# A change to a kernel

A Trainium2 kernel in raw Bass for eight cores. Each change is traced through the code before it is run; then its result is given, and at the end why.

## The inputs

From the reference program:

~~~python
D_MODEL = 2048
BATCH = 1
SEQ = 512
DEPTH = 1
GRID_W = 64
CTX_LEN = 256
EPS = 1e-6
NEG_INF = -1e30
NA_HEADS = 16
NA_HEAD_DIM = 64
NA_WIDTH = NA_HEADS * NA_HEAD_DIM
NA_WIN_H = 8
NA_WIN_W = 16
NA_QBLOCK_W = 16
NA_BAND_W = NA_QBLOCK_W + NA_WIN_W
NA_SCALE = NA_HEAD_DIM ** -0.5
MLA_HEADS = 8
MLA_NOPE_DIM = 128
MLA_ROPE_DIM = 64
MLA_V_DIM = 128
MLA_WIDTH = MLA_HEADS * MLA_V_DIM
MLA_Q_RANK = 768
MLA_KV_RANK = 512
MLA_Q_BLOCK = 128
MLA_SCALE = (MLA_NOPE_DIM + MLA_ROPE_DIM) ** -0.5
ROPE_THETA = 10000.0
PEER_HEADS = 8
PEER_N_KEYS = 128
PEER_N_EXPERTS = PEER_N_KEYS * PEER_N_KEYS
PEER_KEY_DIM = 256
PEER_TOPK = 16
PEER_TOKEN_BLOCK = 128
IN_SPLITS = (NA_WIDTH, NA_WIDTH, NA_WIDTH, MLA_Q_RANK, MLA_KV_RANK, MLA_ROPE_DIM, D_MODEL, D_MODEL)
IN_COLS = sum(IN_SPLITS)
kernel_name = 'hybrid_natten_mla_peer_dit_block'
_drawn_inputs = setup_inputs
def setup_inputs(seed: int = 0) -> dict:
    key = jax.random.key(seed)
    ks = jax.random.split(key, 24)
    f32 = jnp.float32
    L = DEPTH
    def nrm(k, shape, scale):
        return jax.random.normal(k, shape, f32) * scale
    def gain(k, shape):
        return 1.0 + 0.1 * jax.random.normal(k, shape, f32)
    return {
        'x': nrm(ks[0], (BATCH, SEQ, D_MODEL), 1.0),
        'c': nrm(ks[1], (BATCH, D_MODEL), 1.0),
        'ctx': nrm(ks[2], (BATCH, CTX_LEN, D_MODEL), 1.0),
        'c_ctx': nrm(ks[3], (D_MODEL,), 1.0),
        'w_ada': nrm(ks[4], (L, D_MODEL, 6 * D_MODEL), 0.5 * D_MODEL ** -0.5),
        'b_ada': nrm(ks[5], (L, 6 * D_MODEL), 0.01),
        'g_pre_mix': gain(ks[6], (L, D_MODEL)),
        'g_post_mix': gain(ks[7], (L, D_MODEL)),
        'g_pre_ffn': gain(ks[8], (L, D_MODEL)),
        'g_post_ffn': gain(ks[9], (L, D_MODEL)),
        'w_in': nrm(ks[10], (L, D_MODEL, IN_COLS), D_MODEL ** -0.5),
        'na_rpb': nrm(ks[11], (L, NA_HEADS, 2 * NA_WIN_H - 1, 2 * NA_WIN_W - 1), 0.1),
        'mla_g_q': gain(ks[12], (L, MLA_Q_RANK)),
        'mla_w_q_b': nrm(ks[13], (L, MLA_Q_RANK, MLA_HEADS * (MLA_NOPE_DIM + MLA_ROPE_DIM)), MLA_Q_RANK ** -0.5),
        'mla_g_kv': gain(ks[14], (L, MLA_KV_RANK)),
        'mla_w_kv_b': nrm(ks[15], (L, MLA_KV_RANK, MLA_HEADS * (MLA_NOPE_DIM + MLA_V_DIM)), MLA_KV_RANK ** -0.5),
        'w_branch_a': nrm(ks[16], (L, NA_WIDTH, D_MODEL), NA_WIDTH ** -0.5),
        'w_branch_b': nrm(ks[17], (L, MLA_WIDTH, D_MODEL), MLA_WIDTH ** -0.5),
        'w_out': nrm(ks[18], (L, D_MODEL, D_MODEL), D_MODEL ** -0.5),
        'peer_w_query': nrm(ks[19], (L, D_MODEL, PEER_HEADS * PEER_KEY_DIM), D_MODEL ** -0.5),
        'peer_subkeys': nrm(ks[20], (L, PEER_HEADS, 2, PEER_N_KEYS, PEER_KEY_DIM // 2), (PEER_KEY_DIM // 2) ** -0.5),
        'peer_u': nrm(ks[21], (L, PEER_N_EXPERTS, D_MODEL), D_MODEL ** -0.5),
        'peer_v': nrm(ks[22], (L, PEER_N_EXPERTS, D_MODEL), (PEER_HEADS * PEER_TOPK) ** -0.5),
    }
def setup_inputs(seed=0):
    import zlib
    import numpy as np
    out = dict(_drawn_inputs(seed))
    spreads = {}
    factors = {}
    for name, (base, spread) in spreads.items():
        noise = np.random.default_rng([zlib.crc32(name.encode()), seed]).standard_normal(out[name].shape)
        drawn = base * np.exp(spread * noise) if base else spread * noise
        out[name] = jnp.asarray(drawn.astype(out[name].dtype))
    for name, factor in factors.items():
        out[name] = (out[name] * factor).astype(out[name].dtype)
    return out
~~~

## The kernel

This version passes the check below. Parts that the changes do not touch are left out, as marked.

~~~python
import numpy as np
import concourse.bass as bass
from concourse import mybir
F32 = mybir.dt.float32
F32R = mybir.dt.float32r
U32 = mybir.dt.uint32
ALU = mybir.AluOpType
ACT = mybir.ActivationFunctionType
AX = mybir.AxisListType
NCORES = 8
P = 128
D = 2048
KD = D // P
OWN = 64
ROWS, GRID_W = 8, 64
COLS = GRID_W // NCORES
BAND = 24 * ROWS
CTX = 256
NKV = BAND + CTX
T = 512
TC = T + CTX
NCH = TC // P
EPS = 1e-6
MLA_SCALE = float((128 + 64) ** -0.5)
NA_SCALE = 0.125
RANK = 512
NRC = RANK // P
QRANK = 768
PAIRS = 8
MPAIRS = 4
NEXP = 16384
# ... lines 32 to 35 left out
RING = 16384
W_SEMS = 12
MOD_GROUPS = 4
FILL = [("ada2", u) for u in range(ADA2)] + [("gt2_dve", u) for u in range(GT2_DVE)]
SIZE = {"ada1": 2048, "ckv": 1024, "kpe": 1024, "ka": 2048, "va": 2048, "qa": 2048, "cq": 1536, "gate": 2048,
# ... lines 41 to 44 left out
    def take(name, *ids):
        units.extend((name, i) for i in ids)
    def filler(n):
        units.extend(next(fill) for _ in range(n))
# ... lines 49 to 108 left out
NA_GATES = dict(zip((0, 2, 3, 4, 5, 6, 7, 8), range(8, 24, 2)))
ML_UNITS = [("gate", 24), ("gate", 26), ("gate", 28), ("gate", 30), ("wa", 0), ("wa", 2)]
UNITS = unit_order()
AT = {u: n for n, u in enumerate(UNITS)}
PE_UNITS = [u for u in UNITS if u not in FILL]
PE_AT = {u: n for n, u in enumerate(PE_UNITS)}
def ring_places():
    at, places, pe_free, fill_free = 0, [], [], []
    for n, (name, _) in enumerate(UNITS):
        size = SIZE[name]
        if at + size > RING:
            at = 0
        under = [UNITS[m] for m in range(n) if places[m] < at + size and at < places[m] + SIZE[UNITS[m][0]]]
        under += UNITS[max(n - W_SEMS, 0):max(n - W_SEMS + 1, 0)]
        pe_free.append(max([PE_AT[u] + 1 for u in under if u in PE_AT], default=0))
        fill_free.append(max([FILL.index(u) + 1 for u in under if u not in PE_AT], default=0))
        places.append(at)
        at += size
    return places, pe_free, fill_free
PLACE, PE_FREE, FILL_FREE = ring_places()
FILL_BY_GROUP = (0, 0, 3, 3)
FILL_CKV = 10
FILL_KPE = 3
FILL_KPT = 10
FILL_CQ = 18
N_VEC = 58
VEC_B, VEC_PRE, VEC_GQ, VEC_GKV = 0, 32, 48, 54
U_SLOTS = V_SLOTS = 7
GT2_AT = 8
BATCH = 2
BC_SLOTS = 2
K_BANKS = (7, 0)
GATE_BANKS = (7, 4, 7, 4)
ABS_BANKS = (0, 6, 3, 5)
BRANCH_BANKS = ((4, 1), (0, 7))
def build(nc, a):
    m = {}
    def region(at, *spec):
        for name, shape, dt in spec:
            n = (4 * int(np.prod(shape[1:])) + 31) // 32 * 32
            m[name] = nc.alloc_sbuf_tensor_at(name, shape, dt, offset=at)
            at += n
        assert at <= nc.sbuf_usable_end, (spec[0][0], at, nc.sbuf_usable_end)
        return at
    fixed = region(16512,
                   ("ident", [P, P], F32), ("ones", [P, P], F32), ("halves", [P, P], F32),
                   ("iota", [P, 16], F32), ("vecs", [P, N_VEC], F32), ("cvec", [P, 2 * KD], F32), ("csig", [P, 2 * KD], F32),
                   ("csilu", [P, 2 * KD + 32], F32), ("c1", [P, KD], F32), ("mod1", [P, 32, 2], F32), ("scale1", [P, KD, 2], F32),
                   ("eps", [P, 1], F32), ("ckv_ss", [P, 8], F32), ("ckv_root", [P, 8], F32), ("ckv_rs", [P, 8], F32),
                   ("ss", [P, 8], F32), ("root", [P, 8], F32), ("rs", [P, 8], F32),
                   ("nmax", [P, 16], F32), ("nraw", [P, 4], F32), ("rsum", [P, 16], F32), ("rinv", [P, 16], F32),
                   ("own_rope", [P, 2, 32], F32), ("swap", [P, P], F32),
# ... lines 161 to 179 left out
    region(kv_at, ("q_abs", [P, MPAIRS, NRC, P], F32), ("ml_p", [P, 2, TC], F32), ("ml_pT", [P, 2, NCH, P], F32),
           ("olat", [P, 2, NRC, P], F32))
    row_at = region(vec_at, ("g1", [P, 2, 512], F32), ("scale2", [P, 2, 512], F32), ("gate2", [P, 2, 512], F32),
                    ("xo", [P, 2, 512], F32), ("shift2", [P, 2, 512], F32))
    sel_at = region(row_at, ("gt2_rows", [P, 512], F32))
# ... lines 185 to 203 left out
    N_EARLY = 4
# ... lines 205 to 209 left out
    M = type("M", (), m)
    ps = nc.alloc_psum_tensor("ps", [P, 8, 512], F32)
# ... lines 212 to 218 left out
    (c_ld, const_ld, kt_ld, acc_zero, acc_ld, fill_used, na_ld, c_stage_ld, subk_ld, out_st) = (sem(n) for n in (
        "c_loaded", "consts_loaded", "key_tables_loaded", "sums_cleared", "sums_seeded", "filler_added",
        "na_inputs_loaded", "late_inputs_loaded", "subkeys_loaded", "out_stored"))
# ... lines 222 to 234 left out
    (bm_ok, na_s, na_add, na_max, na_exp, na_rinv, na_p, na_t, na_pT, na_pv, na_o, abs_mm, abs_ok, ml_s, ml_raw, ml_max, ml_exp,
     ml_rinv, ml_p, ml_t, ml_pT, ml_pv, ml_olat, ob_ok) = (sem(n) for n in (
# ... lines 237 to 239 left out
         "ml_latent_copied", "ml_out"))
    (y_part, y_ok, y_t, yT_ok, z_sq, zn_ok, x1_ok, x1_sq, h2_ok, h2n_ok, h2_hi_ok, h2_lo_ok, h2_t, h2T_ok, gt2_rows_ok, gt2_mm, gate2_ok) = (
        sem(n) for n in ("branches_gated", "y_ready", "y_transposed", "yT_ready", "z_squares", "z_normed", "x1_ready",
                         "x1_squares", "h2_ready", "h2_normed", "h2_hi_ready", "h2_lo_ready", "h2_transposed", "h2T_ready", "gate2_rows", "gate2_spread", "gate2_ready"))
    (q_ok, pq_t, qT_ok, sc_mm, sc_ok, tk, te_ok, tex_ok, sel_ok, sel_t, idx_ok, gateT_ok, wz_zero, ident_r_ok, bc, dot_ok,
     dsum_ok, gelu_ok, wz_ok, pv_ok, f_sq, f_n, out_ok) = (sem(n) for n in (
         "query_copied", "query_transposed", "queryT_ready", "key_scores", "key_scores_copied", "topk_step", "top_scores_ready",
         "top_exp_ready", "choice_ready", "choice_transposed", "expert_rows_ready", "expert_gates_ready", "weights_cleared",
         "ident_r_ready", "h2_rows_spread", "dots_ready", "dots_added", "gelu_ready", "weights_ready", "rows_added", "ffn_squares",
         "ffn_normed", "out_ready"))
    def done(unit, i):
        return PE_AT[unit, i] + 1
    half = lambda h: slice(OWN * h, OWN * h + OWN)
    def parts(k):
        return (M.x_kv[:, k, 0:BAND], 0), (M.x_kv[:, k, BAND:NKV], 1), (M.x_rest[:, k, :], 0)
    with nc.Block() as block:
        @block.sync
        def _(sp):
            sp.dma_start(M.cvec[:, :], a["cvec"]).then_inc(c_ld, 16)
            for g in range(MOD_GROUPS):
                ks = slice(4 * g, 4 * g + 4)
                sp.dma_start(M.x_kv[:, ks, :], a["x_kvT"][:, ks, :]).then_inc(x_ld[g], 16)
                sp.dma_start(M.x_rest[:, ks, :], a["x_restT"][:, ks, :]).then_inc(x_ld[g], 16)
            for n, (name, i) in enumerate(UNITS):
                if PE_FREE[n]:
                    sp.wait_ge(unit_done, PE_FREE[n])
                if FILL_FREE[n]:
                    sp.wait_ge(fill_used, FILL_FREE[n])
                sp.dma_start(M.w[:, PLACE[n]:PLACE[n] + SIZE[name]], a[name][i]).then_inc(w_ld[n % W_SEMS], 16)
                if (name, i) == ("wa", 0):
                    sp.wait_ge(na_pv, PAIRS)
                    for t in ("g1", "scale2", "gate2", "xo"):
                        sp.dma_start(m[t][:, :, :], a[t]).then_inc(c_stage_ld, 16)
                    sp.dma_start(M.gt2_rows[:, :], a["b_gt2"]).then_inc(c_stage_ld, 16)
                if (name, i) == ("wa", 7):
                    sp.wait_ge(ml_pv, MPAIRS)
                    sp.dma_start(M.subk[:, :, :], a["subk"]).then_inc(subk_ld, 16)
            sp.wait_ge(out_ok, 1)
            sp.dma_start(a["out"], M.out[:, :, :]).then_inc(out_st, 16)
            sp.wait_ge(out_st, 16)
        @block.gpsimd
        def _(pool):
            pool.memset(M.acc[:, :, :], 0.0).then_inc(acc_zero, 1)
            pool.wait_ge(acc_zero, 1)
            pool.memset(M.kpe[:, :], 0.0).then_inc(kpe_zero, 1)
            pool.dma_start(M.acc[0:1, 0:3, :].rearrange("p s n -> p (s n)"), a["b_ada2"]).then_inc(acc_ld, 16)
            def gather(t, slots, ld, src):
                pool.indirect_dma_start(slots[t % len(slots)][:, :], None, a[src],
                                        bass.IndirectOffsetOnAxis(ap=M.idx[:, t:t + 1], axis=0)
                                        ).then_inc(ld[t % len(slots)], 16)
            pool.wait_ge(idx_ok, 1)
            for t in range(OWN + 2):
                if t == N_EARLY:
                    pool.wait_ge(unit_done, done("gt2", GT2_UNITS - 1))
                if t < OWN:
                    if t >= U_SLOTS:
                        pool.wait_ge(dot_ok, 2 * (t - U_SLOTS) + 2)
                    gather(t, u_slot, u_ld, "peer_u")
                if t >= 2:
                    if t - 2 >= V_SLOTS:
                        pool.wait_ge(pv_ok, t - 2 - V_SLOTS + 1)
                    gather(t - 2, v_slot, v_ld, "peer_v")
        @block.scalar
        def _(act):
            for name in ("ones", "ident", "vecs", "halves", "iota", "own_rope", "swap"):
                act.dma_start(m[name][:], a[name]).then_inc(const_ld, 16)
            for name in ("key_cos", "key_sin"):
# ... lines 307 to 309 left out
            for k in range(KD):
                if k % 4 == 0:
                    act.wait_ge(x_ld[k // 4], 32)
                if k >= 2:
                    act.wait_ge(sq_sum, k)
                act.activation(M.sq[:, k % 2, 0:NKV], M.x_kv[:, k, :], ACT.Square)
                act.activation(M.sq[:, k % 2, NKV:TC], M.x_rest[:, k, :], ACT.Square).then_inc(sq_ok, 1)
            act.wait_ge(ss_ok, 1)
            act.wait_ge(eps_ok, 1)
            act.activation(M.xroot[:, :], psf[:, 1024:1024 + TC], ACT.Sqrt, bias=M.eps[:, 0:1], scale=1.0 / D).then_inc(xroot_ok, 1)
            for g in range(MOD_GROUPS):
                act.wait_ge(unit_done, done("ada1", 8 * g + 7))
# ... lines 322 to 332 left out
            for c in range(NCH):
                act.activation(M.ckv_tok[:, c, :], ps[:, c, :], ACT.Square, accum_out=M.ckv_ss[:, c:c + 1]).then_inc(ckv_sq, 1)
            act.wait_ge(ckv_sq, NCH)
            act.activation(M.ckv_root[:, 0:NCH], M.ckv_ss[:, 0:NCH], ACT.Sqrt, bias=M.eps[:, 0:1], scale=1.0 / RANK
# ... lines 337 to 340 left out
            def k_copy(b):
                act.wait_ge(unit_done, done("ka", b))
                act.activation(M.kT[:, b, :], ps[:, K_BANKS[b % 2], 0:NKV], ACT.Copy).then_inc(k_ok, 1)
            def ckvT_copy(r):
                act.wait_ge(ckv_t, r + 1)
                b = 1 + 2 * (r % 2)
                act.activation(M.ckvT[:, r, :], psf[:, 512 * b:512 * b + TC], ACT.Copy,
                               scale=M.vecs[:, VEC_GKV + r:VEC_GKV + r + 1]).then_inc(ckvT_ok, 1)
# ... lines 349 to 360 left out
            def v_copy(g):
                act.wait_ge(unit_done, done("va", 4 * g + 3))
                act.activation(M.val[:, :, 512 * g:512 * g + 512], ps[:, 1:4, :], ACT.Copy)
                act.activation(M.val_end[:, g, :], ps[:, 4, 0:256], ACT.Copy).then_inc(v_ok, 1)
# ... lines 365 to 374 left out
            act.wait_ge(unit_done, done("cq", 7))
            act.activation(M.cqn[:, :], ps[:, 6, 0:384], ACT.Square, accum_out=M.ss[:, 0:1]).then_inc(cq_sq, 1)
            act.wait_ge(ssum_mm, 1)
            act.activation(M.root[:, 0:1], ps[:, 5, 0:1], ACT.Sqrt, bias=M.eps[:, 0:1], scale=1.0 / QRANK).then_inc(root_ok, 1)
            act.wait_ge(rs_ok, 1)
            act.activation(M.cqn[:, :], ps[:, 6, 0:384], ACT.Copy, scale=M.rs[:, 0:1]).then_inc(cqn_ok, 1)
            act.wait_ge(cq_t, 1)
            for c in range(6):
# ... lines 383 to 388 left out
            def gate_copy(b):
                act.wait_ge(unit_done, done("gate", 8 * b + 7))
                act.activation(M.sg[:, b // 2, b % 2, :], ps[:, GATE_BANKS[b], :], ACT.Copy).then_inc(gate_ok, 1)
# ... lines 392 to 396 left out
            def na_exp_(s):
                act.wait_ge(na_max, s + 1)
                act.activation(M.na_p[:, s % 2, :], ps[:, 6 * (s % 2), 0:NKV], ACT.Exp, bias=M.nmax[:, s:s + 1],
                               accum_out=M.rsum[:, s:s + 1]).then_inc(na_exp, 1)
            def na_pT_(s):
                act.wait_ge(na_t, s + 1)
                b = 3 + 2 * (s % 2)
                act.activation(M.na_pT[:, s % 2, 0:3, :], ps[:, b, 0:384].rearrange("p (c n) -> p c n", n=P), ACT.Copy)
                act.activation(M.na_pT[half(s % 4 // 2), s % 2, 3, :], ps[half(s % 4 // 2), b, 384:512], ACT.Copy).then_inc(na_pT, 1)
# ... lines 406 to 423 left out
            for s in range(MPAIRS + 3):
                if s == 4:
                    gate_copy(3)
                if s < MPAIRS:
# ... lines 428 to 430 left out
                    act.activation(M.ml_p[:, s % 2, :], psf[:, 1024 * (s % 2) + 64:1024 * (s % 2) + 64 + TC], ACT.Exp,
                                   bias=M.nmax[:, 8 + s:9 + s], scale=MLA_SCALE, accum_out=M.rsum[:, 8 + s:9 + s]).then_inc(ml_exp, 1)
                if 1 <= s <= MPAIRS:
                    act.wait_ge(ml_t, s)
# ... lines 435 to 444 left out
            act.wait_ge(unit_done, done("wo", 15))
            act.activation(M.zn[:, :, :], ps[:, 2:4, :], ACT.Square, accum_out=M.ss[:, 1:2]).then_inc(z_sq, 1)
            act.wait_ge(ssum_mm, 2)
            act.activation(M.root[:, 1:2], ps[:, 0, 0:1], ACT.Sqrt, bias=M.eps[:, 0:1], scale=1.0 / D).then_inc(root_ok, 1)
            act.wait_ge(x1_ok, 1)
            act.activation(M.h2[:, :, :], M.x1[:, :, :], ACT.Square, accum_out=M.ss[:, 2:3]).then_inc(x1_sq, 1)
            act.wait_ge(ssum_mm, 3)
            act.activation(M.root[:, 2:3], ps[:, 1, 0:1], ACT.Sqrt, bias=M.eps[:, 0:1], scale=1.0 / D).then_inc(root_ok, 1)
            for j in range(2):
                act.wait_ge(h2_t, j + 1)
                for h in range(2):
                    last = act.activation(M.h2T[:, 8 * j + 4 * h:8 * j + 4 * h + 4, :],
                                          ps[:, 4 + j, :].rearrange("p (c h t) -> p h c t", h=2, t=OWN)[:, h], ACT.Copy)
                last.then_inc(h2T_ok, 1)
            act.activation(M.h2_hi[:, :, :], M.h2[:, :, :], ACT.Copy).then_inc(h2_hi_ok, 1)
            act.activation(M.ident_r[:, :], M.ident[:, :], ACT.Copy).then_inc(ident_r_ok, 1)
            for j in range(2):
                act.wait_ge(unit_done, done("wq", 8 * j + 7))
                act.activation(M.q_sb[:, j, :], ps[:, 6 + j, :], ACT.Copy).then_inc(q_ok, 1)
                act.wait_ge(pq_t, j + 1)
                act.activation(M.qT[:, 4 * j:4 * j + 4, :], ps[:, 2 + j, :].rearrange("p (c n) -> p c n", n=P), ACT.Copy
                               ).then_inc(qT_ok, 1)
                act.wait_ge(sc_mm, j + 1)
                act.activation(M.sc[:, 4 * j:4 * j + 4, :], ps[:, j, :].rearrange("p (c n) -> p c n", n=P), ACT.Copy
                               ).then_inc(sc_ok, 1)
            act.wait_ge(te_ok, 2)
            act.activation(M.tex[:, :, :], M.te[:, :, :], ACT.Exp).then_inc(tex_ok, 1)
            for b in range(OWN // BATCH):
                act.wait_ge(dsum_ok, b + 1)
                ts = slice(BATCH * b, BATCH * b + BATCH)
                act.activation(M.eact[:, ts], M.dsum[:, ts], ACT.Gelu).then_inc(gelu_ok, 1)
            act.wait_ge(pv_ok, OWN)
            act.activation(M.zn[:, :, :], ps[:, 0:2, :], ACT.Square, accum_out=M.ss[:, 3:4]).then_inc(f_sq, 1)
            act.wait_ge(ssum_mm, 4)
            act.activation(M.root[:, 3:4], ps[:, 2, 0:1], ACT.Sqrt, bias=M.eps[:, 0:1], scale=1.0 / D).then_inc(root_ok, 1)
        @block.vector
        def _(dve):
            dve.memset(M.eps[:, :], EPS).then_inc(eps_ok, 1)
            dve.memset(M.csilu[:, 2 * KD:], 0.0).then_inc(csilu_ok, 1)
            dve.wait_ge(csig_ok, 1)
            dve.tensor_tensor(M.csilu[:, 0:2 * KD], M.cvec[:, :], M.csig[:, :], ALU.mult).then_inc(csilu_ok, 1)
            dve.wait_ge(csilu_ok, 2)
            dve.tensor_copy(M.c1[:, :], M.csilu[:, 0:2 * KD].rearrange("p (k c) -> p k c", c=2)[:, :, 0]).then_inc(csilu_ok, 1)
            dve.memset(M.xsum[:, :], 0.0).then_inc(sq_sum, 1)
            for k in range(KD):
                dve.wait_ge(sq_ok, k + 1)
                dve.wait_ge(sq_sum, k + 1)
                dve.tensor_tensor(M.xsum[:, :], M.xsum[:, :], M.sq[:, k % 2, :], ALU.add).then_inc(sq_sum, 1)
            dve.wait_ge(xroot_ok, 1)
            dve.reciprocal(M.xrs[:, :], M.xroot[:, :]).then_inc(xrs_ok, 1)
            dve.wait_ge(xrs_ok, 1)
            taken = [0]
            def fill(n):
                for u in range(taken[0], taken[0] + n):
                    at, (k, section) = AT[FILL[u]], (u % KD, u // KD)
                    dve.wait_ge(w_ld[at % W_SEMS], 16 * (at // W_SEMS + 1))
                    if u:
                        dve.wait_ge(fill_used, u)
                    dve.scalar_tensor_tensor(M.acc[:, section, :], M.w[:, PLACE[at]:PLACE[at] + D], M.c1[:, k:k + 1],
                                             M.acc[:, section, :], ALU.mult, ALU.add).then_inc(fill_used, 1)
                taken[0] += n
            def x_normed(k0, k1):
                for k in range(k0, k1):
                    dve.tensor_tensor(M.x_kv[:, k, :], M.x_kv[:, k, :], M.xrs[:, 0:NKV], ALU.mult)
                    dve.tensor_tensor(M.x_rest[:, k, :], M.x_rest[:, k, :], M.xrs[:, NKV:TC], ALU.mult).then_inc(xn_ok, 1)
            dve.wait_ge(const_ld, 16 * 7)
            dve.wait_ge(csilu_ok, 3)
            dve.wait_ge(acc_ld, 16)
            x_normed(0, 12)
            for g in range(MOD_GROUPS):
                ks = slice(4 * g, 4 * g + 4)
                if g == 1:
                    x_normed(12, KD)
# ... lines 518 to 520 left out
                for t in range(2):
                    kt = slice(KD * t + 4 * g, KD * t + 4 * g + 4)
                    dve.tensor_tensor(M.mod1[:, kt, :].rearrange("p (j n) c -> p j n c", n=2),
                                      ps[:, 6, 0:256].rearrange("p (n t j r) -> p t j n r", n=2, t=2, j=2)[:, t, :, :, 0:2],
                                      M.vecs[:, VEC_B + KD * t + 4 * g:VEC_B + KD * t + 4 * g + 4].rearrange("p (j n) -> p j n", n=2)
                                      .unsqueeze(3).to_broadcast([P, 2, 2, 2]), ALU.add).then_inc(mod1_ok, 1)
                dve.wait_ge(mod1_ok, 2 * g + 2)
                dve.scalar_tensor_tensor(M.scale1[:, ks, :], M.mod1[:, KD + 4 * g:KD + 4 * g + 4, :], 1.0,
                                         M.vecs[:, VEC_PRE + 4 * g:VEC_PRE + 4 * g + 4].unsqueeze(2).to_broadcast([P, 4, 2]),
                                         ALU.add, ALU.mult).then_inc(scale1_ok, 1)
                dve.wait_ge(scale1_ok, g + 1)
                for k in (4 * g, 4 * g + 2):
# ... lines 533 to 543 left out
            def rope(out, src, tmp, cos, sin, mul, mul_n, ok):
                x1, x2 = src[:, :, 0:32], src[:, :, 32:64]
                dve.tensor_tensor(tmp[0], x2, sin, ALU.mult)
                dve.tensor_tensor(tmp[1], x1, sin, ALU.mult)
                dve.tensor_tensor(out[:, :, 0:32], x1, cos, ALU.mult)
                dve.tensor_tensor(out[:, :, 32:64], x2, cos, ALU.mult).then_inc(mul, 1)
                dve.wait_ge(mul, mul_n)
                dve.tensor_tensor(out[:, :, 0:32], out[:, :, 0:32], tmp[0], ALU.subtract)
                dve.tensor_tensor(out[:, :, 32:64], out[:, :, 32:64], tmp[1], ALU.add).then_inc(ok, 1)
            dve.wait_ge(unit_done, done("kpe", 0))
            dve.wait_ge(kpe_zero, 1)
# ... lines 555 to 561 left out
            dve.wait_ge(kp_t, 1)
            dve.tensor_tensor(M.kpe_s[:, :], ps[:, 6, 0:NKV], M.key_sin[:, :], ALU.mult).then_inc(kp_mul, 1)
            dve.wait_ge(kp_mul, 1)
            dve.tensor_tensor(M.kpT[:, :], M.kpT[:, :], M.kpe_s[:, :], ALU.add).then_inc(kpT_ok, 1)
            dve.wait_ge(na_ld, 32)
            dve.tensor_tensor(M.bias[:, :, :], M.bias[:, :, :], M.mask[:, :].unsqueeze(1).to_broadcast([P, PAIRS, BAND]),
                              ALU.add).then_inc(bm_ok, 1)
            fill(FILL_CQ)
            dve.wait_ge(root_ok, 1)
            dve.reciprocal(M.rs[:, 0:1], M.root[:, 0:1]).then_inc(rs_ok, 1)
            fill(ADA2 + GT2_EARLY - taken[0])
            dve.wait_ge(unit_done, done("qb", 5))
# ... lines 574 to 577 left out
            def softmax_norm(p, exp, n, col, rinv, probs):
                dve.wait_ge(exp, n)
                dve.reciprocal(M.rinv[:, col:col + 1], M.rsum[:, col:col + 1]).then_inc(rinv, 1)
                dve.wait_ge(rinv, n)
                dve.tensor_scalar(p, p, M.rinv[:, col:col + 1], None, ALU.mult).then_inc(probs, 1)
            dve.wait_ge(bm_ok, 1)
            for s in range(PAIRS + 2):
                if s < PAIRS:
                    b = 6 * (s % 2)
                    dve.wait_ge(na_s, s + 1)
                    dve.tensor_tensor(ps[:, b, 0:BAND], ps[:, b, 0:BAND], M.bias[:, s, :], ALU.add).then_inc(na_add, 1)
                    dve.wait_ge(na_add, s + 1)
                    dve.tensor_reduce(M.nmax[:, s:s + 1], ps[:, b, 0:NKV], AX.X, ALU.max, negate=True).then_inc(na_max, 1)
# ... lines 591 to 596 left out
            for s in range(MPAIRS + 3):
                if s < MPAIRS:
# ... lines 599 to 601 left out
                    dve.wait_ge(ml_raw, s + 1)
                    dve.tensor_scalar(M.nmax[:, 8 + s:9 + s], M.nraw[:, s:s + 1], MLA_SCALE, None, ALU.mult).then_inc(ml_max, 1)
                    softmax_norm(M.ml_p[:, s % 2, :], ml_exp, s + 1, 8 + s, ml_rinv, ml_p)
                if 2 <= s < MPAIRS + 2:
# ... lines 606 to 616 left out
            dve.wait_ge(conv_mm, 1)
            dve.tensor_tensor(M.g1[:, :, :], ps[:, 2:4, :], M.g1[:, :, :], ALU.mult).then_inc(conv_ok, 1)
            dve.wait_ge(conv_mm, 2)
            dve.tensor_copy(M.shift2[:, :, :], ps[:, 5:7, :]).then_inc(conv_ok, 1)
            dve.wait_ge(sig_ok, 1)
            for j in range(2):
                dve.wait_ge(unit_done, done("wb", 4 * j + 3))
                for i in range(2):
                    dve.tensor_tensor(M.sg[:, i, j, :], M.sg[:, i, j, :], ps[:, BRANCH_BANKS[j][i], :], ALU.mult).then_inc(y_part, 1)
                dve.wait_ge(y_part, 2 * j + 2)
                dve.tensor_tensor(M.y[:, j, :], M.sg[:, 0, j, :], M.sg[:, 1, j, :], ALU.add).then_inc(y_ok, 1)
                if j == 0:
                    dve.wait_ge(conv_mm, 3)
                    dve.scalar_tensor_tensor(M.scale2[:, :, :], ps[:, 2:4, :], 1.0, M.scale2[:, :, :], ALU.add, ALU.mult
                                             ).then_inc(conv_ok, 1)
            dve.wait_ge(root_ok, 2)
            dve.reciprocal(M.rs[:, 1:2], M.root[:, 1:2]).then_inc(rs_ok, 1)
            dve.wait_ge(rs_ok, 2)
            dve.wait_ge(conv_ok, 3)
            dve.scalar_tensor_tensor(M.zn[:, :, :], ps[:, 2:4, :], M.rs[:, 1:2], M.g1[:, :, :], ALU.mult, ALU.mult).then_inc(zn_ok, 1)
            dve.wait_ge(zn_ok, 1)
            dve.tensor_tensor(M.x1[:, :, :], M.xo[:, :, :], M.zn[:, :, :], ALU.add).then_inc(x1_ok, 1)
            dve.wait_ge(root_ok, 3)
            dve.reciprocal(M.rs[:, 2:3], M.root[:, 2:3]).then_inc(rs_ok, 1)
            dve.wait_ge(rs_ok, 3)
            dve.scalar_tensor_tensor(M.h2[:, :, :], M.x1[:, :, :], M.rs[:, 2:3], M.scale2[:, :, :], ALU.mult, ALU.mult).then_inc(h2n_ok, 1)
            dve.wait_ge(h2n_ok, 1)
            dve.tensor_tensor(M.h2[:, :, :], M.h2[:, :, :], M.shift2[:, :, :], ALU.add).then_inc(h2_ok, 1)
            dve.wait_ge(h2_hi_ok, 1)
            dve.tensor_tensor(M.h2_lo[:, :, :], M.h2[:, :, :], M.h2_hi[:, :, :].bitcast(F32), ALU.subtract).then_inc(h2_lo_ok, 1)
            step = [0]
            def did(ins):
                ins.then_inc(tk, 1)
                step[0] += 1
            def after():
                dve.wait_ge(tk, step[0])
            def top16(vals, idx, src, tmp, groups):
                for g in range(groups):
# ... lines 655 to 666 left out
            for j in range(2):
                dve.wait_ge(sc_ok, j + 1)
                top16(M.topv, M.topi, M.sc[:, 4 * j:4 * j + 4, :], M.cand2, 4)
                did(dve.tensor_copy(M.topf[:, :, :], M.topi[:, :, :]))
                halves = M.topv[:, :, :].rearrange("p (q s) n -> p q s n", s=2)
                did(dve.tensor_tensor(M.cand[:, :, :].rearrange("p q (x y) -> p q x y", y=16),
                                      halves[:, :, 0, :].unsqueeze(3).to_broadcast([P, 2, 16, 16]),
                                      halves[:, :, 1, :].unsqueeze(2).to_broadcast([P, 2, 16, 16]), ALU.add))
                after()
                top16(M.tv, M.tpos, M.cand, M.cand3, 2)
# ... lines 677 to 687 left out
                for q in range(2):
                    did(dve.tensor_tensor(M.eqk[:, q], M.eq[:, q],
                                          M.topf[:, 2 * q:2 * q + 2, :].unsqueeze(2).to_broadcast([P, 2, 16, 16]), ALU.mult))
                after()
                did(dve.tensor_reduce(M.pick[:, :, :, :], M.eqk[:, :, :, :, :], AX.X, ALU.add))
                after()
                did(dve.scalar_tensor_tensor(M.sel_i[:, 2 * j:2 * j + 2, :], M.pick[:, :, 0, :], float(P), M.pick[:, :, 1, :],
                                             ALU.mult, ALU.add))
                after()
            dve.sem_inc(sel_ok, 1)
            dve.wait_ge(sel_t, 1)
            for i in range(2):
                last = dve.tensor_copy(M.idx[half(i), :], ps[half(i), 4 + 2 * i, 0:OWN])
            last.then_inc(idx_ok, 1)
            dve.wait_ge(tex_ok, 1)
            did(dve.tensor_reduce(M.tsum[:, :], M.tex[:, :, :], AX.X, ALU.add))
            after()
            did(dve.reciprocal(M.tinv[:, :], M.tsum[:, :]))
            after()
            dve.tensor_tensor(M.sel_g[:, :, :], M.tex[:, :, :], M.tinv[:, :].unsqueeze(2).to_broadcast([P, 4, 16]), ALU.mult
                              ).then_inc(sel_ok, 1)
            dve.wait_ge(sel_t, 2)
            for i in range(2):
                last = dve.tensor_copy(M.gateT[half(i), :], ps[half(i), 5 + 2 * i, 0:OWN])
            last.then_inc(gateT_ok, 1)
            dve.memset(M.wz[:, :, :], 0.0).then_inc(wz_zero, 1)
            def weigh(b):
                ts = slice(BATCH * b, BATCH * b + BATCH)
                dve.wait_ge(gelu_ok, b + 1)
                diagonal = M.wz[:, :, :].rearrange("p t s -> p (t s)")[:, BATCH * b * (OWN + 1):(BATCH * (b + 1) - 1) * (OWN + 1) + 1:OWN + 1]
                dve.tensor_tensor(diagonal, M.eact[:, ts], M.gateT[:, ts], ALU.mult).then_inc(wz_ok, 1)
            dve.wait_ge(gateT_ok, 1)
            dve.wait_ge(wz_zero, 1)
            for t in range(OWN):
                dve.wait_ge(u_ld[t % U_SLOTS], 16 * (t // U_SLOTS + 1))
                for j in range(2):
                    n = 2 * t + j
                    dve.wait_ge(bc, n + 1)
                    b = 4 + 2 * (n % BC_SLOTS)
                    rows = u_slot[t % U_SLOTS][:, 1024 * j:1024 * j + 1024]
                    dve.scalar_tensor_tensor(rows, rows, 1.0, psf[:, 512 * b:512 * b + 1024], ALU.mult, ALU.mult,
                                             accum_out=M.dots[:, t, j:j + 1]).then_inc(dot_ok, 1)
                if t % BATCH == BATCH - 1:
                    dve.wait_ge(dot_ok, 2 * t + 2)
                    ts = slice(t - BATCH + 1, t + 1)
                    dve.tensor_tensor(M.dsum[:, ts], M.dots[:, ts, 0], M.dots[:, ts, 1], ALU.add).then_inc(dsum_ok, 1)
                if t % BATCH == 0 and t:
                    weigh(t // BATCH - 1)
                if t == GT2_AT:
                    dve.wait_ge(unit_done, done("gt2", GT2_UNITS - 1))
                    for q in range(4):
                        r = slice(32 * q, 32 * q + 1)
                        last = dve.tensor_tensor(M.gt2_rows[r, :], M.gt2_rows[r, :], ps[r, 3, :], ALU.add)
                    last.then_inc(gt2_rows_ok, 1)
                if t in (GT2_AT + 4, GT2_AT + 8):
                    j = (t - GT2_AT) // 4 - 1
                    dve.wait_ge(gt2_mm, j + 1)
                    dve.tensor_tensor(M.gate2[:, j, :], ps[:, 2 + j, :], M.gate2[:, j, :], ALU.mult).then_inc(gate2_ok, 1)
            weigh(OWN // BATCH - 1)
            dve.wait_ge(root_ok, 4)
            dve.reciprocal(M.rs[:, 3:4], M.root[:, 3:4]).then_inc(rs_ok, 1)
            dve.wait_ge(rs_ok, 4)
            dve.wait_ge(gate2_ok, 2)
            dve.scalar_tensor_tensor(M.zn[:, :, :], ps[:, 0:2, :], M.rs[:, 3:4], M.gate2[:, :, :], ALU.mult, ALU.mult).then_inc(f_n, 1)
            dve.wait_ge(f_n, 1)
            dve.tensor_tensor(M.out[:, :, :], M.x1[:, :, :], M.zn[:, :, :], ALU.add).then_inc(out_ok, 1)
        @block.tensor
        def _(pe):
            def w_ready(name, i):
                n = AT[name, i]
                pe.wait_ge(w_ld[n % W_SEMS], 16 * (n // W_SEMS + 1))
                return M.w[:, PLACE[n]:PLACE[n] + SIZE[name]]
            def rows(bank, name, i, xT, k0, first, last, width=512):
                w = w_ready(name, i).rearrange("p (k h n) -> p k h n", h=2, n=width)
                n = w.shape[1]
                for k in range(n):
                    for h in range(2):
                        t = pe.matmul(ps[half(h), bank, 0:width], xT[:, k0 + k, :], w[:, k, h, :],
                                      start=first and k == 0, stop=last and k == n - 1)
                t.then_inc(unit_done, 1)
            def ada1_unit(n):
                g, i = n // 8, n % 8
                w = w_ready("ada1", n).rearrange("p (k n) -> p k n", n=1024)
                if i == 0 and g:
                    pe.wait_ge(rows_ok, g)
                for kk in range(2):
                    k = 2 * i + kk
                    for q in range(4):
                        t = pe.matmul(ps[32 * q:32 * q + 32, 7, 0:256], M.csilu[:, 2 * k:2 * k + 32], w[:, kk, 256 * q:256 * q + 256],
                                      start=(k == 0), stop=(k == KD - 1))
                t.then_inc(unit_done, 1)
            def mod_columns(g):
                pe.wait_ge(rows_ok, g + 1)
                if g:
                    pe.wait_ge(mod1_ok, 2 * g)
                for n in range(2):
                    t = pe.transpose(ps[:, 6, P * n:P * n + P], M.mrow[:, P * n:P * n + P], M.ident[:, :])
                t.then_inc(cols_ok, 1)
            def chunk(c, k):
                if P * c + P <= NKV:
                    return [(slice(0, P), M.x_kv[:, k, P * c:P * c + P])]
                if P * c >= NKV:
                    return [(slice(0, P), M.x_rest[:, k, P * c - NKV:P * c + P - NKV])]
                return [(half(0), M.x_kv[:, k, P * c:NKV]), (half(1), M.x_rest[:, k, 0:P * c + P - NKV])]
            def ckv_unit(u):
                w = w_ready("ckv", u).rearrange("p (k n) -> p k n", n=RANK)
                for i in range(2):
                    k = 2 * u + i
                    pe.wait_ge(h_odd if k % 2 else h_even, k // 2 + 1)
                    for c in range(NCH):
                        for rows_of, x in chunk(c, k):
                            t = pe.matmul(ps[rows_of, c, :], x, w[:, i, :], start=(k == 0), stop=(k == KD - 1))
                t.then_inc(unit_done, 1)
            def kpe_unit():
                w = w_ready("kpe", 0).rearrange("p (k n) -> p k n", n=64)
                for k in range(KD):
                    pe.matmul(ps[half(0), 6, 0:NKV], w[:, k, :], M.x_kv[:, k, :], start=(k == 0), stop=(k == KD - 1))
                    t = pe.matmul(ps[half(1), 6, 0:TC - NKV], w[:, k, :], M.x_rest[:, k, :], start=(k == 0), stop=(k == KD - 1))
                t.then_inc(unit_done, 1)
# ... lines 807 to 829 left out
            def k_block(b):
                w = w_ready("ka", b).rearrange("p (k n) -> p k n", n=P)
                if b == 1:
                    pe.wait_ge(ckv_ok, NCH)
                if b >= 2:
                    pe.wait_ge(k_ok, b - 1)
                for k in range(KD):
                    t = pe.matmul(ps[:, K_BANKS[b % 2], 0:NKV], w[:, k, :], M.x_kv[:, k, :],
                                  start=(k == 0), stop=(k == KD - 1))
                t.then_inc(unit_done, 1)
            def ckvT(r):
                if r >= 2:
                    pe.wait_ge(ckvT_ok, r - 1)
                for c in range(NCH):
                    at = 512 * (1 + 2 * (r % 2)) + P * c
                    t = pe.transpose(psf[:, at:at + P], M.ckv_tok[:, c, P * r:P * r + P], M.ident[:, :])
                t.then_inc(ckv_t, 1)
# ... lines 847 to 855 left out
            def own_unit(bank, name, i, width=512):
                rows(bank, name, i, M.h_own, 2 * i, i == 0, i == 7, width)
            def gate_unit(i):
                b = i // 8
                if i % 8 == 0 and b >= 2:
                    pe.wait_ge(gate_ok, b - 1)
                rows(GATE_BANKS[b], "gate", i, M.h_own, 2 * (i % 8), i % 8 == 0, i % 8 == 7)
            def square_sum(col, bank):
                pe.matmul(ps[:, bank, 0:1], M.halves[:, :], M.ss[:, col:col + 1], start=True, stop=True).then_inc(ssum_mm, 1)
            def v_unit(n):
                g, k0 = n // 4, 4 * (n % 4)
                w = w_ready("va", n).rearrange("p (k n) -> p k n", n=512)
                if g and k0 == 0:
                    pe.wait_ge(v_ok, g)
                for k in range(k0, k0 + 4):
                    for c in range(3):
                        pe.matmul(ps[:, 1 + c, :], M.x_kv[:, k, P * c:P * c + P], w[:, k - k0, :], start=(k == 0), stop=(k == KD - 1))
                    for h in range(2):
                        t = pe.matmul(ps[half(h), 4, 0:256], M.x_kv[:, k, 3 * P:NKV], w[:, k - k0, 256 * h:256 * h + 256],
                                      start=(k == 0), stop=(k == KD - 1))
                t.then_inc(unit_done, 1)
            def qb_unit(i):
                w = w_ready("qb", i)
                for h in range(2):
                    pe.matmul(ps[half(h), 5, :], M.cqT[:, i, :], w[:, 512 * h:512 * h + 512], start=(i == 0), stop=(i == 5))
                for h in range(2):
                    t = pe.matmul(ps[half(h), 6, 0:256], M.cqT[:, i, :], w[:, 1024 + 256 * h:1280 + 256 * h],
                                  start=(i == 0), stop=(i == 5))
                t.then_inc(unit_done, 1)
# ... lines 885 to 1033 left out
            def mod2_rows(section, bank):
                pe.wait_ge(fill_used, KD * (section + 1))
                for j in range(2):
                    for h in range(2):
                        at = 1024 * j + 512 * h
                        t = pe.matmul(ps[half(h), bank + j, :], M.ones[:, 0:OWN], M.acc[:, section, at:at + 512],
                                      start=True, stop=True)
                t.then_inc(conv_mm, 1)
            def transposed(x, j, bank, sem_done):
                for c in range(4):
                    t = pe.transpose(ps[:, bank, P * c:P * c + P], x[:, j, P * c:P * c + P], M.ident[:, :])
                t.then_inc(sem_done, 1)
# ... lines 1046 to 1097 left out
            def gt2_unit(i):
                w, k = w_ready("gt2", i), GT2_DVE + i
                for q in range(4):
                    t = pe.matmul(ps[32 * q:32 * q + 1, 3, :], M.c1[:, k:k + 1], w[:, 512 * q:512 * q + 512],
                                  start=False, stop=(k == KD - 1))
                t.then_inc(unit_done, 1)
            def choice(x, sel):
                pe.wait_ge(sel_ok, x + 1)
                for i in range(2):
                    t = pe.matmul(ps[half(i), 4 + x + 2 * i, 0:OWN], sel[half(i), :, :].rearrange("p c e -> p (c e)"),
                                  M.ident[half(i), half(i)], start=True, stop=True)
                t.then_inc(sel_t, 1)
            for i in range(GT2_UNITS - GT2_LATE):
                gt2_unit(i)
            choice(0, M.sel_i)
            for i in range(GT2_UNITS - GT2_LATE, GT2_UNITS):
                gt2_unit(i)
            choice(1, M.sel_g)
            def spread(t, j):
                n = 2 * t + j
                if n >= BC_SLOTS:
                    pe.wait_ge(dot_ok, n - BC_SLOTS + 1)
                for h in range(2):
                    out, pick = ps[:, 4 + 2 * (n % BC_SLOTS) + h, :], M.ident_r[:, OWN * h + t:OWN * h + t + 1].to_broadcast([P, P])
                    pe.matmul(out, pick, M.h2_hi[:, j, :], start=True, stop=False)
                    last = pe.matmul(out, pick, M.h2_lo[:, j, :], start=False, stop=True)
                last.then_inc(bc, 1)
            def add_rows(t):
                pe.wait_ge(wz_ok, t // BATCH + 1)
                pe.wait_ge(v_ld[t % V_SLOTS], 16 * (t // V_SLOTS + 1))
                for j in range(2):
                    for h in range(2):
                        at = 1024 * j + 512 * h
                        last = pe.matmul(ps[half(h), j, :], M.wz[:, t, :], v_slot[t % V_SLOTS][:, at:at + 512],
                                         start=(t == 0), stop=(t == OWN - 1))
                last.then_inc(pv_ok, 1)
            pe.wait_ge(ident_r_ok, 1)
            pe.wait_ge(h2_lo_ok, 1)
            pe.wait_ge(gateT_ok, 1)
            for t in range(OWN):
                spread(t, 0)
                spread(t, 1)
                if t in (GT2_AT + 3, GT2_AT + 7):
                    j = (t - GT2_AT) // 4
                    pe.wait_ge(gt2_rows_ok, 1)
                    for h in range(2):
                        q = 32 * (2 * j + h)
                        last = pe.matmul(ps[half(h), 2 + j, :], M.ident[:, q:q + 1].to_broadcast([P, OWN]), M.gt2_rows[:, :],
                                         start=True, stop=True)
                    last.then_inc(gt2_mm, 1)
                if t > BATCH:
                    add_rows(t - BATCH - 1)
            for t in range(OWN - BATCH - 1, OWN):
                add_rows(t)
            pe.wait_ge(f_sq, 1)
            square_sum(3, 2)
def row_form(x):
    return np.ascontiguousarray(x.reshape(OWN, 2, 2, 512).transpose(2, 0, 1, 3).reshape(P, 2, 512))
def core_tokens(c):
    own = list(range(COLS * c, COLS * c + COLS))
    start = min(max(COLS * c - 8, 0), GRID_W - BAND // ROWS)
    band = [x for x in range(start, start + BAND // ROWS) if x not in own]
    rest = [x for x in range(GRID_W) if x not in own and x not in band]
    return [np.array([(r, x) for r in range(ROWS) for x in cols]) for cols in (own, band, rest)]
def shared_arrays(b_ada, w_ada, g_pre_mix, g_post_mix, g_pre_ffn, g_post_ffn, w_in, mla_g_q, mla_w_q_b, mla_g_kv, mla_w_kv_b,
                  w_branch_a, w_branch_b, w_out, peer_w_query, peer_subkeys, peer_u, peer_v, c, c_ctx):
    con = np.ascontiguousarray
    e = np.cumsum([0, 1024, 1024, 1024, QRANK, RANK, 64, D, D])
    qa, ka, va, cq, ckv, kpe, ga, gb = (w_in[0][:, e[i]:e[i + 1]] for i in range(8))
    def by_rows(w, width=512):
        k, n = w.shape
        return con(w.reshape(k // 256, 2, P, n // (2 * width), 2, width).transpose(3, 0, 2, 1, 4, 5)).reshape(-1, P, 4 * width)
    wq = mla_w_q_b[0].reshape(6, P, MPAIRS, 2, 192)
    qb = np.concatenate([wq[..., :128].transpose(0, 1, 3, 2, 4).reshape(6, P, 1024),
                         wq[..., 128:].transpose(0, 1, 3, 2, 4).reshape(6, P, 512)], axis=2)
    wkv = mla_w_kv_b[0].reshape(RANK, 8, 256)
    pq = peer_w_query[0].reshape(D, 2, 2, 2, 2, P).transpose(0, 1, 3, 2, 4, 5).reshape(D, D)
# ... lines 1175 to 1178 left out
    return {
        "cvec": con(np.stack([c[0], c_ctx], axis=1).reshape(KD, P, 2).transpose(1, 0, 2).reshape(P, 2 * KD)),
        "ident": np.eye(P, dtype=np.float32), "ones": np.ones((P, P), np.float32),
        "halves": (h[:, None] % OWN == h[None, :] % OWN).astype(np.float32),
        "swap": con(np.kron(np.eye(2), np.kron([[0, 1], [-1, 0]], np.eye(32)))).astype(np.float32),
        "iota": np.tile(np.arange(16, dtype=np.float32), (P, 1)),
# ... lines 1185 to 1204 left out
def core_arrays(core, x, ctx, na_rpb):
# ... lines 1206 to 1208 left out
    def rotation(t):
        inv = (10000.0 ** (-np.arange(16, dtype=np.float32) / np.float32(16))).astype(np.float32)
        ang = (t.astype(np.float32)[:, :, None] * inv).reshape(len(t), 32)
        return np.stack([np.cos(ang), np.sin(ang)]).astype(np.float32)
# ... lines 1213 to 1216 left out
    def by_dim(table):
        out = np.zeros((2, 2, 32, NKV), np.float32)
        out[0], out[1, :, :, 0:TC - NKV] = table[0:NKV].T, table[NKV:TC].T
        return out.reshape(P, NKV)
# ... lines 1221 to 1223 left out
    return {
        "x_kvT": np.ascontiguousarray(xT[:, :, 0:NKV]), "x_restT": np.ascontiguousarray(xT[:, :, NKV:TC]),
        "xo": row_form(x[0][index(own)]),
        "own_rope": np.ascontiguousarray(np.tile(rotation(own), (1, 2, 1)).transpose(1, 0, 2)),
        "key_cos": by_dim(key_rope[0]), "key_sin": by_dim(key_rope[1]),
        "bias": np.ascontiguousarray(na_rpb[0][:, dy, dx].reshape(PAIRS, 2, OWN, BAND).transpose(1, 2, 0, 3).reshape(P, PAIRS, BAND)),
        "mask": np.tile(np.where((off >= 0) & (off < 16), np.float32(0), np.float32(-1e30)), (2, 1)).astype(np.float32),
    }
def program(nc, arrays):
    a = {k: nc.dram_tensor(k, x.shape, F32, kind="ExternalInput").ap() for k, x in arrays.items()}
    a["out"] = nc.dram_tensor("out", (P, 2, 512), F32, kind="ExternalOutput").ap()
    build(nc, a)
# ... lines 1236 to 1251 left out
~~~

## The check

Each version is built for the chip and then run in the instruction-level simulator with its race detector on. The run must end, and the outputs must be finite and agree with the reference within bounds. A version can fail by a data race, a semaphore race, a deadlock, NaN or inf, wrong values, a read of memory that it has not written, or a refusal by the build. The simulator fills memory that was never written with NaN and refuses most reads of bytes that still belong to an earlier tile.

## Change 1, to the kernel above

~~~diff
--- before.py
+++ after.py
@@ -135,7 +135,7 @@
 VEC_B, VEC_PRE, VEC_GQ, VEC_GKV = 0, 32, 48, 54
 U_SLOTS = V_SLOTS = 7
 GT2_AT = 8
-BATCH = 2
+LAG = 2
 BC_SLOTS = 2
 K_BANKS = (7, 0)
 GATE_BANKS = (7, 4, 7, 4)
@@ -274,9 +274,10 @@
                 if (name, i) == ("wa", 7):
                     sp.wait_ge(ml_pv, MPAIRS)
                     sp.dma_start(M.subk[:, :, :], a["subk"]).then_inc(subk_ld, 16)
-            sp.wait_ge(out_ok, 1)
-            sp.dma_start(a["out"], M.out[:, :, :]).then_inc(out_st, 16)
-            sp.wait_ge(out_st, 16)
+            for j in range(2):
+                sp.wait_ge(out_ok, j + 1)
+                sp.dma_start(a["out"][:, j, :], M.out[:, j, :]).then_inc(out_st, 16)
+            sp.wait_ge(out_st, 32)
         @block.gpsimd
         def _(pool):
             pool.memset(M.acc[:, :, :], 0.0).then_inc(acc_zero, 1)
@@ -469,12 +470,15 @@
                                ).then_inc(sc_ok, 1)
             act.wait_ge(te_ok, 2)
             act.activation(M.tex[:, :, :], M.te[:, :, :], ACT.Exp).then_inc(tex_ok, 1)
-            for b in range(OWN // BATCH):
-                act.wait_ge(dsum_ok, b + 1)
-                ts = slice(BATCH * b, BATCH * b + BATCH)
-                act.activation(M.eact[:, ts], M.dsum[:, ts], ACT.Gelu).then_inc(gelu_ok, 1)
+            for t in range(OWN):
+                act.wait_ge(dsum_ok, t + 1)
+                act.activation(M.eact[:, t:t + 1], M.dsum[:, t:t + 1], ACT.Gelu).then_inc(gelu_ok, 1)
+            act.activation(M.root[:, 4:5], M.eps[:, 0:1], ACT.Sqrt)
             act.wait_ge(pv_ok, OWN)
-            act.activation(M.zn[:, :, :], ps[:, 0:2, :], ACT.Square, accum_out=M.ss[:, 3:4]).then_inc(f_sq, 1)
+            for j, step in ((1, 0), (0, 1)):
+                if step:
+                    act.wait_ge(f_n, 1)
+                act.activation(M.h2[:, j, :], ps[:, j, :], ACT.Square, accum_out=M.ss[:, 3 + step:4 + step]).then_inc(f_sq, 1)
             act.wait_ge(ssum_mm, 4)
             act.activation(M.root[:, 3:4], ps[:, 2, 0:1], ACT.Sqrt, bias=M.eps[:, 0:1], scale=1.0 / D).then_inc(root_ok, 1)
         @block.vector
@@ -711,11 +715,9 @@
                 last = dve.tensor_copy(M.gateT[half(i), :], ps[half(i), 5 + 2 * i, 0:OWN])
             last.then_inc(gateT_ok, 1)
             dve.memset(M.wz[:, :, :], 0.0).then_inc(wz_zero, 1)
-            def weigh(b):
-                ts = slice(BATCH * b, BATCH * b + BATCH)
-                dve.wait_ge(gelu_ok, b + 1)
-                diagonal = M.wz[:, :, :].rearrange("p t s -> p (t s)")[:, BATCH * b * (OWN + 1):(BATCH * (b + 1) - 1) * (OWN + 1) + 1:OWN + 1]
-                dve.tensor_tensor(diagonal, M.eact[:, ts], M.gateT[:, ts], ALU.mult).then_inc(wz_ok, 1)
+            def weigh(t):
+                dve.wait_ge(gelu_ok, t + 1)
+                dve.tensor_tensor(M.wz[:, t, t:t + 1], M.eact[:, t:t + 1], M.gateT[:, t:t + 1], ALU.mult).then_inc(wz_ok, 1)
             dve.wait_ge(gateT_ok, 1)
             dve.wait_ge(wz_zero, 1)
             for t in range(OWN):
@@ -727,12 +729,9 @@
                     rows = u_slot[t % U_SLOTS][:, 1024 * j:1024 * j + 1024]
                     dve.scalar_tensor_tensor(rows, rows, 1.0, psf[:, 512 * b:512 * b + 1024], ALU.mult, ALU.mult,
                                              accum_out=M.dots[:, t, j:j + 1]).then_inc(dot_ok, 1)
-                if t % BATCH == BATCH - 1:
-                    dve.wait_ge(dot_ok, 2 * t + 2)
-                    ts = slice(t - BATCH + 1, t + 1)
-                    dve.tensor_tensor(M.dsum[:, ts], M.dots[:, ts, 0], M.dots[:, ts, 1], ALU.add).then_inc(dsum_ok, 1)
-                if t % BATCH == 0 and t:
-                    weigh(t // BATCH - 1)
+                dve.wait_ge(dot_ok, 2 * t + 2)
+                dve.tensor_tensor(M.dsum[:, t:t + 1], M.dots[:, t, 0:1], M.dots[:, t, 1:2], ALU.add).then_inc(dsum_ok, 1)
+                weigh(t)
                 if t == GT2_AT:
                     dve.wait_ge(unit_done, done("gt2", GT2_UNITS - 1))
                     for q in range(4):
@@ -743,14 +742,18 @@
                     j = (t - GT2_AT) // 4 - 1
                     dve.wait_ge(gt2_mm, j + 1)
                     dve.tensor_tensor(M.gate2[:, j, :], ps[:, 2 + j, :], M.gate2[:, j, :], ALU.mult).then_inc(gate2_ok, 1)
-            weigh(OWN // BATCH - 1)
+            dve.wait_ge(pv_ok, OWN)
+            dve.wait_ge(gate2_ok, 2)
+            for j in range(2):
+                if j:
+                    dve.wait_ge(f_sq, 1)
+                dve.tensor_tensor(M.zn[:, j, :], ps[:, j, :], M.gate2[:, j, :], ALU.mult).then_inc(f_n, 1)
             dve.wait_ge(root_ok, 4)
             dve.reciprocal(M.rs[:, 3:4], M.root[:, 3:4]).then_inc(rs_ok, 1)
             dve.wait_ge(rs_ok, 4)
-            dve.wait_ge(gate2_ok, 2)
-            dve.scalar_tensor_tensor(M.zn[:, :, :], ps[:, 0:2, :], M.rs[:, 3:4], M.gate2[:, :, :], ALU.mult, ALU.mult).then_inc(f_n, 1)
-            dve.wait_ge(f_n, 1)
-            dve.tensor_tensor(M.out[:, :, :], M.x1[:, :, :], M.zn[:, :, :], ALU.add).then_inc(out_ok, 1)
+            dve.wait_ge(f_n, 2)
+            for j in range(2):
+                dve.scalar_tensor_tensor(M.out[:, j, :], M.zn[:, j, :], M.rs[:, 3:4], M.x1[:, j, :], ALU.mult, ALU.add).then_inc(out_ok, 1)
         @block.tensor
         def _(pe):
             def w_ready(name, i):
@@ -1123,7 +1126,7 @@
                     last = pe.matmul(out, pick, M.h2_lo[:, j, :], start=False, stop=True)
                 last.then_inc(bc, 1)
             def add_rows(t):
-                pe.wait_ge(wz_ok, t // BATCH + 1)
+                pe.wait_ge(wz_ok, t + 1)
                 pe.wait_ge(v_ld[t % V_SLOTS], 16 * (t // V_SLOTS + 1))
                 for j in range(2):
                     for h in range(2):
@@ -1145,12 +1148,14 @@
                         last = pe.matmul(ps[half(h), 2 + j, :], M.ident[:, q:q + 1].to_broadcast([P, OWN]), M.gt2_rows[:, :],
                                          start=True, stop=True)
                     last.then_inc(gt2_mm, 1)
-                if t > BATCH:
-                    add_rows(t - BATCH - 1)
-            for t in range(OWN - BATCH - 1, OWN):
+                if t >= LAG:
+                    add_rows(t - LAG)
+            for t in range(OWN - LAG, OWN):
                 add_rows(t)
-            pe.wait_ge(f_sq, 1)
-            square_sum(3, 2)
+            pe.wait_ge(f_sq, 2)
+            for i in range(2):
+                t = pe.matmul(ps[:, 2, 0:1], M.halves[:, :], M.ss[:, 3 + i:4 + i], start=(i == 0), stop=(i == 1))
+            t.then_inc(ssum_mm, 1)
 def row_form(x):
     return np.ascontiguousarray(x.reshape(OWN, 2, 2, 512).transpose(2, 0, 1, 3).reshape(P, 2, 512))
 def core_tokens(c):
~~~

### Trace

1. Hunks in order.
 - `BATCH = 2` becomes `LAG = 2`.
 - SP: `out` is stored in two DMAs, on `out_ok` 1 and 2; the final wait is `out_st` 32.
 - ACT: Gelu runs once per token on `dsum`/`eact` `[:, t:t+1]`. A Sqrt of `eps` goes into `root[:, 4:5]`. Two Squares read banks 1 then 0, write `h2[:, j, :]` and sum into `ss[:, 3]` and `ss[:, 4]`.
 - DVE: `weigh(t)` writes a single `wz[:, t, t:t+1]`; the `dsum` add runs per token.
 - DVE tail: `zn = ps * gate2` per bank, then `out = zn * rs + x1` per half.
 - PE: `add_rows` waits for `wz_ok` at t+1 and trails by `LAG`. Two accumulating matmuls into `ps[:, 2, 0:1]` replace `square_sum(3, 2)`.

2. Does a removed name survive? `BATCH` was used in the Gelu loop, in `weigh`, in the dsum block, and in `add_rows` with its loops. Every printed use is replaced. The `BATCH` in the input program is the reference's own.

3. Per-token chain, t = 0.
 - PE `spread(0,0)` and `spread(0,1)` have n = 0 and 1, so no `dot_ok` wait; `bc` becomes 1 and 2.
 - DVE computes two dots (`dot_ok` 2), waits `2 * t + 2` = 2, and adds `dots[:, 0, 0:1]` and `dots[:, 0, 1:2]` into `dsum[:, 0:1]`. All three are [P,1]. `dsum_ok` is 1.
 - ACT waits for 1 and raises `gelu_ok` to 1. DVE `weigh(0)` waits for 1, so `eact` is written before it is read; `wz_ok` is 1.
 - `gateT_ok` and `wz_zero` were waited for before the loop, so neither the same-engine memset of `wz` nor the copy into `gateT` is raced.

4. Can DVE's stall on Gelu close a cycle? At t = 30, PE's `spread(30,0)` (n = 60) waits for `dot_ok` 59 and `spread(30,1)` waits for 60, both of which are dots of token 29. `add_rows(28)` then waits for `wz_ok` 29, produced by `weigh(28)`. That needs only the dots and Gelu of 28, and the spreads of 28 were issued two trips earlier. ACT in this stretch waits only on `dsum_ok`. Nothing leads back to PE's blocked instruction.

5. Pool side of the shorter lag. PE's `add_rows(t-2)` needs V row t-2, which pool issues in its trip t after U row t.
 - Pool trip 30 waits for `dot_ok` 2*23+2 = 48 and `pv_ok` 30-2-7+1 = 22. Both are behind PE's position.
 - At trip 4 pool waits for the last gt2 unit, which PE completes before its spread loop.
 - Last trips: pool 65 gathers V 63 after `pv_ok` 57-1 = 56... recomputed: 65-2-7+1 = 57, the `add_rows` of token 56. PE reaches `add_rows(62)` and `(63)` in the tail loop, needing `wz_ok` 63 and 64. DVE provides exactly 64 increments.
 Every `add_rows` from 0 to 63 is called once: t = 2..63 gives 0..61, and the tail gives 62 and 63.

6. Could `wz` be written while PE reads it? `add_rows(t)` reads row `wz[:, t, :]`. Its only non-zero element is written by `weigh(t)`, and later weighs touch later rows. `wz_ok >= t+1` orders it. The column placement [t, t] is the same diagonal as the old stride of OWN+1.

7. Earlier first `add_rows`, at t = 2 rather than 3: banks 0 and 1 were last read by ACT's `sc` copies. DVE waited for `sc_ok` 2 before the top-k that leads to `gateT_ok`, which PE waits for before the loop. The new start is still behind those readers.

8. gt2 work inside the loop.
 - DVE reads bank 3 at t = 8. PE writes bank 2 at t = 11 only after `gt2_rows_ok`.
 - DVE at t = 12 waits for `gt2_mm` 1, issued in PE trip 11 before `add_rows(9)`. At t = 16 it waits for 2, from trip 15.
 - PE reaches trip 15's matmul after spreads needing dots of token 14 and `add_rows` up to 12. DVE at 12 needs nothing beyond trip 11, so there is no cycle.

9. Bank conflict in the tail? After `pv_ok` 64, ACT reads bank 1 (`j=1, step=0`) while DVE reads bank 0 (`j=0`); the Trainium skill's PSUM page makes even two reads of one bank a collision, but these are two banks. ACT's second Square reads bank 0 after `f_n` 1, which is DVE's completed bank 0 read. DVE's second product reads bank 1 after `f_sq` 1, ACT's completed bank 1 read. Neither first access waits on the other engine, so the crossed waits cannot deadlock. PE writes both banks last in `add_rows(63)`, and both engines wait for `pv_ok` 64.

10. ACT's scratch moved from `zn` to `h2`. Who still reads `h2`? ACT's own cast, DVE's `h2_lo` subtraction and PE's transposes. PE waits for `h2_lo_ok` before the spreads and its own transposes precede them, so `pv_ok` 64 orders all of it. Which bytes does `h2` share? The allocation lines are left out. `gate2` and `x1` are live across the original write of `h2`, so they cannot lie under it. U and V slots are finished by then, and `out` is written after `root_ok` 4, itself after both Squares. Whether `zn` overlaps `h2` is not shown by printed lines; they are separate names and no printed line places one on the other.

11. The sum of squares. `ss` is [P, 8], so column 4 exists, and both columns are written before PE's `f_sq` 2. The matmul group has `start` on i = 0 and `stop` on i = 1, same bank and output, so it gives halves·(ss3 + ss4), the old total over both j. Bank 2's earlier reader is DVE's `gate2` j = 0 product, finished before `f_n` 1 through program order and `gate2_ok` 2. DVE may be reading bank 1 during this write, a different bank. Only the last matmul increments `ssum_mm`, 3 to 4, and ACT waits for 4.

12. Dummy Sqrt: `eps` was waited for with `eps_ok` early on ACT; `root` has 8 columns, and no printed line reads column 4. It raises no semaphore, and no wait counts it. The real `root_ok` still reaches 4.

13. Final arithmetic. `zn[:, j]` = ps·gate2, after `gate2_ok` 2 and before `f_n` 2, which DVE waits for before reading. `rs_ok` 4 covers the reciprocal. `out` = zn·rs + x1 equals the old x1 + ps·rs·gate2. Operands are SBUF tensors of [P,512] with a [P,1] fp32 scalar, all starting at partition 0, so the VectorE two-input quadrant hazard does not apply. The zn product takes one PSUM input, which is legal.

14. Stores: `out_ok` 1 releases half 0 and `out_ok` 2 releases half 1, both from DVE's in-order queue. Two DMAs share `out_st`, which the skill's DMA page warns about for intermediate values, but the only wait is for the full 32, after which both have landed. They write disjoint halves of `a["out"]`.

15. Weighing: no printed line yields a failure. The riskiest access is the crossed reading of banks 0 and 1 by ACT and DVE; `act.wait_ge(f_n, 1)` and `dve.wait_ge(f_sq, 1)` close it. The remaining doubt is the unseen placement of `h2` against `zn`. The forecast is a pass.

Verdict before the run: it passes the check (chance of passing: 90 in 100).

### Result

The version passed the check. It also gave the right result on a Trainium2 chip.

## Why change 1 passed

A near version failed with a data race:

~~~text
PsumBankConflict: PSUM bank conflict (core 0): DVE READ(ps) and the earlier Activation READ(ps) both use PSUM bank 0, partitions 0-31, and nothing orders them: the earlier instruction is Activation instruction #245 and engine DVE is only synchronized with Activation instructions through #243.
Prior Instruction I-1780 : ACT Activation wait:S[rows_added]>=64 out=[dt.float32@h2_124_set:[[1024, 128], [1, 1024]], dt.float32@ss_64_set+3:[[8, 128], [1, 1]]] in=[dt.float32@ps_set:[[4096, 128], [1, 1024]], 0, 1, 0] func=ActivationFunctionType.Square  update:S[ffn_squares]++1
[cut]
~~~

From that version to this one:

~~~diff
--- before.py
+++ after.py
@@ -476,5 +476,8 @@
             act.activation(M.root[:, 4:5], M.eps[:, 0:1], ACT.Sqrt)
             act.wait_ge(pv_ok, OWN)
-            act.activation(M.h2[:, :, :], ps[:, 0:2, :], ACT.Square, accum_out=M.ss[:, 3:4]).then_inc(f_sq, 1)
+            for j, step in ((1, 0), (0, 1)):
+                if step:
+                    act.wait_ge(f_n, 1)
+                act.activation(M.h2[:, j, :], ps[:, j, :], ACT.Square, accum_out=M.ss[:, 3 + step:4 + step]).then_inc(f_sq, 1)
             act.wait_ge(ssum_mm, 4)
             act.activation(M.root[:, 3:4], ps[:, 2, 0:1], ACT.Sqrt, bias=M.eps[:, 0:1], scale=1.0 / D).then_inc(root_ok, 1)
@@ -742,9 +745,12 @@
             dve.wait_ge(pv_ok, OWN)
             dve.wait_ge(gate2_ok, 2)
-            dve.tensor_tensor(M.zn[:, :, :], ps[:, 0:2, :], M.gate2[:, :, :], ALU.mult).then_inc(f_n, 1)
+            for j in range(2):
+                if j:
+                    dve.wait_ge(f_sq, 1)
+                dve.tensor_tensor(M.zn[:, j, :], ps[:, j, :], M.gate2[:, j, :], ALU.mult).then_inc(f_n, 1)
             dve.wait_ge(root_ok, 4)
             dve.reciprocal(M.rs[:, 3:4], M.root[:, 3:4]).then_inc(rs_ok, 1)
             dve.wait_ge(rs_ok, 4)
-            dve.wait_ge(f_n, 1)
+            dve.wait_ge(f_n, 2)
             for j in range(2):
                 dve.scalar_tensor_tensor(M.out[:, j, :], M.zn[:, j, :], M.rs[:, 3:4], M.x1[:, j, :], ALU.mult, ALU.add).then_inc(out_ok, 1)
@@ -1147,6 +1153,8 @@
             for t in range(OWN - LAG, OWN):
                 add_rows(t)
-            pe.wait_ge(f_sq, 1)
-            square_sum(3, 2)
+            pe.wait_ge(f_sq, 2)
+            for i in range(2):
+                t = pe.matmul(ps[:, 2, 0:1], M.halves[:, :], M.ss[:, 3 + i:4 + i], start=(i == 0), stop=(i == 1))
+            t.then_inc(ssum_mm, 1)
 def row_form(x):
     return np.ascontiguousarray(x.reshape(OWN, 2, 2, 512).transpose(2, 0, 1, 3).reshape(P, 2, 512))
~~~

The easiest place to break is the tail, where ACT squares the PSUM sums while DVE multiplies the same sums by `gate2`. Both engines are released by `pv_ok` 64. The rule, from the message and the PSUM skill page, is that two engines may not touch one bank on the same partitions unordered, two reads included.

In the near version ACT read `ps[:, 0:2, :]` in one Square and DVE read `ps[:, 0:2, :]` in one product. DVE had no wait on that Square, and the message says so: DVE READ and Activation READ, bank 0, with DVE synchronized only through Activation instruction #243 while the Square is #245.

Here each engine first takes a different bank: ACT bank 1, DVE bank 0. They then swap. `act.wait_ge(f_n, 1)` holds the Square of bank 0 until DVE's product of bank 0 is complete, and `dve.wait_ge(f_sq, 1)` holds DVE's product of bank 1 until ACT's first Square is complete. Neither first access waits on the other, so the swap cannot deadlock. The two partial sums in `ss` columns 3 and 4 are joined by the two matmuls into `ps[:, 2, 0:1]`, issued after `f_sq` 2, so the total over 2048 columns is kept.

The trace in hindsight. Step 9 decided it. Step 8 counts "`add_rows` up to 12" rightly: before the gt2 matmuls of trip 15, PE has issued `add_rows` in trips up to 14, so up to token 14 - 2 = 12. Its sentence "DVE at 12 needs nothing beyond trip 11" is false as written: before the `gt2_mm` wait, DVE's dots of token 12 wait for `bc` 25 and 26, from PE's trip 12. Those spreads need only dots of token 11, so the conclusion that there is no cycle holds. Step 7's bank claim is supported by `sc_ok` 2. Step 11 names the last reader of bank 2 rightly, and `gate2_ok` 2 covers it, so it stands.

Step 10 rested on left-out allocation lines for `h2` and `zn`; the pass settles that doubt for the simulator, and the correct chip run agrees. Step 12's `root` column 4 is likewise unread in printed lines only.

To carry over. When two engines are made to read the same PSUM result at once, list the banks each instruction spans and check that a completed-read semaphore separates every shared bank, reads against reads included; with crossed waits, check that neither engine's first access waits on the other engine.
